# A change to a kernel

A Trainium2 kernel in raw Bass. Each change is traced through the code before it is run; then its result is given, and at the end why.

## The inputs

From the reference program:

~~~python
D_MODEL = 1024
BATCH = 1
SEQ = 256
DEPTH = 1
HEAD_DIM = 64
N_Q_HEADS = 8
N_KV_HEADS = 2
Q_PER_KV = N_Q_HEADS // N_KV_HEADS
ATTN_WIDTH = N_Q_HEADS * HEAD_DIM
KV_WIDTH = N_KV_HEADS * HEAD_DIM
WINDOW = 128
ATTN_BLOCK = WINDOW
ROPE_THETA = 10000.0
CONV_WIDTH = D_MODEL - ATTN_WIDTH
CONV_K = 3
IN_PROJ_WIDTH = ATTN_WIDTH + 2 * KV_WIDTH + 3 * CONV_WIDTH
SPLITS = (ATTN_WIDTH, ATTN_WIDTH + KV_WIDTH, ATTN_WIDTH + 2 * KV_WIDTH,
          ATTN_WIDTH + 2 * KV_WIDTH + CONV_WIDTH, ATTN_WIDTH + 2 * KV_WIDTH + 2 * CONV_WIDTH)
PEER_HEADS = 8
PEER_KEYS = 128
PEER_EXPERTS = PEER_KEYS * PEER_KEYS
PEER_TOPK = 16
PEER_QDIM = 256
PEER_HALF = PEER_QDIM // 2
PEER_CHUNK = 128
N_MOD = 6
EPS = 1e-6
NEG = -1e30
N_META = 16
S5_WIDTH = D_MODEL // 2
S5_GROUP = 16
S5_GROUPS = S5_WIDTH // S5_GROUP
S5_STATE = 64
DT_MIN = 1e-3
DT_MAX = 1e-1
M_HEADS = 4
M_DK = D_MODEL // 8
M_DV = D_MODEL // 4
M_QK_WIDTH = M_HEADS * M_DK
M_V_WIDTH = M_HEADS * M_DV
M_CHUNK = 64
def setup_inputs(seed=0):
    out = dict(first_inputs(seed))
    for name, value in second_inputs(seed + 1).items():
        if name != "x":
            out[name + "_2"] = value
    return out
def setup_inputs(seed=0):
    import zlib
    import numpy as np
    out = dict(_drawn_inputs(seed))
    spreads = {}
    factors = {'norm1_g': 6.857,
     'q_norm_g': 8.0,
     'k_norm_g': 8.0,
     'sinks': 64.0,
     'attn_out_g': 8.0,
     'conv_out_g': 8.0,
     'norm2_g': 8.0,
     'peer_wq': 3.906,
     'peer_subkeys': 3.933,
     'peer_u': 4.337,
     'peer_v': 3.873,
     'qk_conv_b_2': 8.0,
     's5_lambda_re_2': 64.0,
     's5_lambda_im_2': 58.248,
     's5_log_dt_2': 60.952,
     's5_b_re_2': 64.0,
     's5_b_im_2': 64.0,
     's5_c_re_2': 64.0,
     's5_c_im_2': 64.0,
     'm_norm_g_2': 7.803,
     'ln1_b_2': 2.681,
     'b_up_2': 4.607,
     'ln2_b_2': 2.759}
    for name, (base, spread) in spreads.items():
        noise = np.random.default_rng([zlib.crc32(name.encode()), seed]).standard_normal(out[name].shape)
        drawn = base * np.exp(spread * noise) if base else spread * noise
        out[name] = __import__('jax').numpy.asarray(drawn.astype(out[name].dtype))
    for name, factor in factors.items():
        out[name] = (out[name] * factor).astype(out[name].dtype)
    return out
~~~

## The kernel

This version passes the check below. Parts that the changes do not touch are left out, as marked.

~~~python
from contextlib import ExitStack
import math
import numpy as np
import concourse.bass as bass
from concourse import mybir
ALU = mybir.AluOpType
ACT = mybir.ActivationFunctionType
F32 = mybir.dt.float32
U32 = mybir.dt.uint32
I32 = mybir.dt.int32
X = mybir.AxisListType.X
P = 128
D = 1024
KD = D // P
SEQ = 256
TT = SEQ // P
META = 16
LEN = META + SEQ
# ... lines 19 to 29 left out
HEADS, KEYS, TOPK = 8, 128, 16
HP = 2 * HEADS
S5G, S5H, S5P = 32, 16, 64
SI = S5G * S5P // P
MH, DK, DV = 4, 128, 256
# ... lines 35 to 43 left out
RING = 3
# ... lines 45 to 47 left out
NU = 5
NV = 7
ACC = 4
ROUTE = 2 * TOPK
EXPERTS = HEADS * TOPK
# ... lines 53 to 65 left out
    def add(name, w, c, n, k0=0, kt=KD, gs=()):
# ... lines 67 to 74 left out
    for j, nm in enumerate(("cb", "cc", "cu")):
# ... lines 76 to 82 left out
    for nm, c in (("u", U0), ("q2", Q0), ("k2", K0)):
# ... lines 84 to 86 left out
    for nm, c in (("o2", O0), ("gs", GS0), ("gm", GM0)):
# ... lines 88 to 108 left out
GROUP_BANK, GROUP_USE = {}, {}
# ... lines 110 to 119 left out
def build(nc, T, out):
    with ExitStack() as ctx:
        def sb(name, shape, dt=F32):
            return ctx.enter_context(nc.sbuf_tensor(name, shape, dt))
        def sem(name):
            return ctx.enter_context(nc.semaphore(name))
        def over(ap, axis, n):
            ap = ap.unsqueeze(axis)
            shape = list(ap.shape)
            shape[axis] = n
            return ap.broadcast_to(shape)
        ring = sb("weight_ring", [P, RING, CHUNK])
        xres = sb("xres", [P, TT, D])
        featT = sb("featT", [P, KD, LEN])
        hbuf = sb("hbuf", [P, TT, D])
        modr = sb("modr", [P, 6 * D])
        wk = sb("work", [P, 8704])
        G = sb("gathered", [P, GW * D])
        vec = sb("vectors", [P, 4 * D])
        pack = sb("pack", [P, PACK_W])
        ident = sb("ident", [P, P])
        ones = sb("ones", [P, P])
        mask = sb("mask", [P, 2, P])
        causal = sb("causal", [P, P])
# ... lines 144 to 150 stand in the diff
        expert_idx = sb("expert_idx", [P, 2, ROUTE], U32)
        expert_gate = sb("expert_gate", [P, 2, ROUTE])
        bn = sb("bn", [P, TT, 2, 6])
        mv = sb("mean_var", [P, TT + 1, 2])
        dots = sb("dots", [P, TOPK])
# ... lines 156 to 165 left out
        psum = ctx.enter_context(nc.psum_tensor("psum", [P, 8, 512], F32))
        def pk(name):
            a, b = PACK_AT[name]
            return pack[:, a:b]
# ... lines 170 to 172 left out
        S = G[:, 3840:4864].rearrange("p (j k) -> p j k", j=QPK)
# ... lines 174 to 212 left out
        bd = wk[:, 7168:8192].rearrange("p (s n) -> p s n", s=2)
        s5c = wk[:, 8192:8448].rearrange("p (s i) -> p s i", s=16)
        s5k = wk[:, 8448:8464].bitcast(I32)
        turn_b = [mask[:, :, :].rearrange("p b (i n) -> p (b i) n", n=16),
# ... lines 217 to 219 left out
        turn_k = wk[:, 1056:1328].bitcast(I32).rearrange("p (i n) -> p i n", i=SI)
        turn_kf = wk[:, 1328:1600].rearrange("p (i n) -> p i n", i=SI)
        turn_raw = wk[:, 1600:1872].rearrange("p (i n) -> p i n", i=SI)
        turn_a = modr[:, 4248:4792].rearrange("p (s i n) -> p s i n", s=2, i=SI)
# ... lines 224 to 231 stand in the diff
        gs = G[:, 5132:7180].rearrange("p (t n) -> p t n", t=TT)
        gm = G[:, 7180:9228].rearrange("p (t n) -> p t n", t=TT)
        qkT = G[:, 9228:11404].rearrange("p (m n) -> p m n", m=8)
        row_b = G[0:MH, 11404:12220].rearrange("p (s n) -> p s n", s=3)
        num_banks = [psum[:, b:b + 2, 0:DV + 1] for b in (6, 4)]
        QW = 4 * LEN
        s5t = [wk[:, QW * i:QW * (i + 1)].rearrange("p (i n) -> p i n", i=4) for i in range(8)]
        PT = wk[:, 0:3072].rearrange("p (b h n) -> p b h n", b=3, h=MH)
# ... lines 240 to 248 left out
        turned = sem("turned")
# ... lines 250 to 253 left out
        def flag(name):
            if name not in S_:
                S_[name] = sem(name)
            return S_[name]
        def group_wait(eng, name, i):
            g = (name, i)
            eng.wait_ge(bank_full[GROUP_BANK[g]], GROUP_USE[g] + 1)
        def bank_of(name, i):
            return psum[:, GROUP_BANK[(name, i)], :]
        def read_out(ins, name, i):
            ins.then_inc(bank_free[GROUP_BANK[(name, i)]], 1)
# ... lines 265 to 278 left out
        turns = [("ada", i, 0) for i in range(4)]
# ... lines 280 to 282 left out
        for t in range(TT):
            for s in range(NKV):
                turns += [("ada", i, 0) for i in UNIT_ADA[NKV * t + s]]
                turns += [("P", t, 2 * s + b) for b in range(t + 1)]
        turns += [("m", t, 0) for t in range(TT)]
# ... lines 288 to 295 stand in the diff
        turn_no = {u: n for n, u in enumerate(turns)}
        def turn_bank(*u):
            return psum[:, 4 + turn_no[u] % 2, :]
        def turn_wait(eng, *u):
            eng.wait_ge(turned, turn_no[u] + 1)
        def turn_read_wait(eng, *u):
            eng.wait_ge(turn_read, turn_no[u] + 1)
        def read_wait(eng, name, i):
            g = (name, i)
            eng.wait_ge(bank_free[GROUP_BANK[g]], GROUP_USE[g] + 1)
        def summed_wait(eng, t):
            eng.wait_ge(flag("expert_summed"), EXPERTS * (t + 1))
        def tile_range(t):
            return (0 if t == 0 else META + P), META + (t + 1) * P
# ... lines 310 to 312 left out
        def _(sp):
            for c, (_, w, k0, kt, col, n) in enumerate(CHUNKS):
                if c >= RING:
# ... lines 316 to 318 left out
                    elif c - RING in LAST_USE:
                        group_wait(sp, *LAST_USE[c - RING])
                    else:
                        sp.wait_ge(flag("down_used"), c - RING - (len(CHUNKS) - 8) + 1)
                dst = ring[:, c % RING, 0:kt * n].rearrange("p (k n) -> p k n", k=kt)
                src = T[w].rearrange("(k p) n -> p k n", p=P)[:, k0:k0 + kt, col:col + n]
                sp.dma_start(dst, src).then_inc(ring_full[c % RING], 16)
                if c == LAST_WQ + RING:
                    turn_read_wait(sp, "sc", TT - 1, 3)
                    for dst, name in ((ln0_g, "ln0_g_2"), (ln0_b, "ln0_b_2")):
                        sp.dma_start(dst, rowvec(name, 0, D)).then_inc(flag("in_ln0"), 16)
# ... lines 330 to 340 left out
                sp.wait_ge(flag("fin_ready"), t + 1)
                sp.dma_start(out[t * P:(t + 1) * P, :], fin[:, t, :]).then_inc(flag("stored"), 16)
            sp.wait_ge(flag("stored"), 16 * TT)
        @block.gpsimd
# ... lines 345 to 351 stand in the diff
            pool.iota(iota_t[:, :], [[1, LEN]], base=0, channel_multiplier=0,
                      allow_small_or_imprecise_dtypes=True)
            pool.iota(iota16[:, :], [[1, TOPK]], base=0, channel_multiplier=0,
                      allow_small_or_imprecise_dtypes=True)
# ... lines 356 to 358 left out
            pool.affine_select(out=ident[:, :], in_=ident[:, :], compare_op=ALU.not_equal, fill=1.0,
                               base=0, pattern=[[-1, P]], channel_multiplier=1)
            pool.affine_select(out=mask[:, 0, :], in_=mask[:, 0, :], compare_op=ALU.is_gt, fill=NEG,
                               base=0, pattern=[[1, P]], channel_multiplier=-1)
            pool.affine_select(out=mask[:, 1, :], in_=mask[:, 1, :], compare_op=ALU.is_ge, fill=NEG,
                               base=0, pattern=[[-1, P]], channel_multiplier=1)
            pool.affine_select(out=causal[:, :], in_=causal[:, :], compare_op=ALU.is_ge, fill=0.0,
                               base=0, pattern=[[1, P]], channel_multiplier=-1)
# ... lines 367 to 372 stand in the diff
            pool.drain().then_inc(flag("consts"), 1)
            def gather_u(e):
                r, k, slot = e // ROUTE, e % ROUTE, e % NU
# ... lines 376 to 396 left out
            for t in range(3):
                for n in range(2):
                    read_wait(pool, "v2", 3 * n + t)
# ... lines 400 to 404 left out
            for i, (nm, dst) in enumerate((("o2", otok), ("gs", gs), ("gm", gm))):
                for j in range(2 * TT):
                    read_wait(pool, nm, j)
# ... lines 408 to 417 left out
        def _(pe):
            used = [0]
            def begin_turn(*u):
                if turn_no[u] >= 2:
                    pe.wait_ge(turn_read, turn_no[u] - 1)
                return turn_bank(*u)
            def transpose_tile(name, t, src, rows_=P, ready=None):
                for q in range(2):
                    bank = begin_turn(name, t, q)
                    if ready and q == 0:
                        pe.wait_ge(*ready)
                    for j in range(4):
                        k = 4 * q + j
                        last = pe.transpose(bank[:, j * rows_:(j + 1) * rows_],
                                            src[:, k * P:(k + 1) * P], ident[0:rows_, 0:rows_])
                    last.then_inc(turned, 1)
            def next_chunk():
                c = used[0]
                used[0] += 1
# ... lines 437 to 453 stand in the diff
            def ada(i):
                w = next_chunk()
                bank = begin_turn("ada", i, 0)
# ... lines 457 to 460 left out
                last.then_inc(turned, 1)
            def ada_sum(i):
                turn_read_wait(pe, "ada", i, 0)
# ... lines 464 to 471 left out
            def tile_by_tile(name, src, ready, products, turn=None, before=None):
# ... lines 473 to 479 left out
                for t in range(TT):
# ... lines 481 to 484 left out
                    turn_read_wait(pe, name, t, units - 1)
# ... lines 486 to 493 left out
            def first_chunk(name, ready, nm):
                w = next_chunk()
                transpose_tile(name, 0, hbuf[:, 0, :], ready=(flag(ready), 1))
                turn_read_wait(pe, name, 0, 1)
                for t in range(TT):
                    lo, hi = t * P, (t + 1) * P
                    for m in range(4):
                        bank, use = GROUP_BANK[(nm, m)], GROUP_USE[(nm, m)]
                        if t == 0:
                            pe.wait_ge(bank_free[bank], use)
# ... lines 504 to 508 left out
                        if t:
                            last.then_inc(bank_full[bank], 1)
                    if t == 0:
                        turn_read_wait(pe, name, 1, 1)
# ... lines 513 to 522 left out
            for t in range(TT):
# ... lines 524 to 527 left out
                last.then_inc(turned, 1)
# ... lines 529 to 531 left out
            last.then_inc(turned, 1)
# ... lines 533 to 540 left out
            for t in range(TT):
                nk = P * (t + 1)
                for s in range(NKV):
# ... lines 544 to 555 left out
                    for b in range(t + 1):
# ... lines 557 to 560 left out
                        last.then_inc(turned, 1)
                    turn_read_wait(pe, "P", t, 2 * s + t)
# ... lines 563 to 569 left out
            def turn_attention(t):
# ... lines 571 to 575 left out
                last.then_inc(turned, 1)
            tile_by_tile("m", None, None, two_chunks("out1"), turn=turn_attention,
                         before="conv_merged")
            def score_step(b):
                for a in range(4 * b, 4 * b + 4):
                    read_wait(pe, "wq", a)
                for t in range(TT):
# ... lines 583 to 587 left out
                    last.then_inc(turned, 1)
# ... lines 589 to 604 left out
            in2_chunks = {}
            def tile_columns(nm, t):
                if t == 0:
                    in2_chunks[nm] = next_chunk()
                lo, hi = tile_range(t)
                for m in range(4):
                    by_feature(nm + str(t), m, in2_chunks[nm], m, lo, hi)
            for m in range(4, 8):
                read_wait(pe, "wq", m)
# ... lines 614 to 624 left out
            for e in range(EXPERTS):
                sum_expert(EXPERTS + e)
                if e == 40:
                    transpose_tile("meta", 0, xmeta, rows_=META, ready=(flag("meta_ready"), 1))
                    transpose_tile("h0", 0, hbuf[:, 0, :], ready=(flag("h0_ready"), 1))
                    turn_read_wait(pe, "h0", 0, 1)
                if e == 44:
                    in2_chunks["u"] = next_chunk()
                if e in (44, 46, 48, 50):
                    m = (e - 44) // 2
                    by_feature("u0", m, in2_chunks["u"], m, *tile_range(0))
                if e == 60:
                    in2_chunks["q2"] = next_chunk()
# ... lines 638 to 648 stand in the diff
                for k in range(KD):
# ... lines 650 to 695 stand in the diff
            for t in range(TT):
                lo = META + t * P
                pe.transpose(bank[:, MH * (1 + t):MH * (2 + t)], row_b[:, 0, lo:lo + P],
                             ident[0:MH, 0:MH])
                last = pe.transpose(bank[:, MH * (3 + t):MH * (4 + t)], row_b[:, 2, lo:lo + P],
# ... lines 701 to 706 stand in the diff
                                 ident[0:MH, h:h + 1].broadcast_to([MH, P]), row_b[:, 1, META:LEN],
                                 start=True, stop=True)
            last.then_inc(flag("mbc_full"), 1)
# ... lines 710 to 715 left out
            pe.wait_ge(flag("conv2_done"), 1)
# ... lines 717 to 737 left out
            def heads_pair(n):
# ... lines 739 to 741 left out
                elif n == 1:
                    turn_read_wait(pe, "ga", 0, 0)
# ... lines 744 to 779 left out
        def _(act):
            def load(dst, src, name):
                act.dma_start(dst, src).then_inc(flag(name), 16)
# ... lines 783 to 799 left out
            def read_turn(dst, src, *u, func=None, **kw):
                turn_wait(act, *u)
                ins = act.activation(dst, src, func, **kw) if func else act.copy(dst, src)
                ins.then_inc(turn_read, 1)
# ... lines 804 to 820 left out
            def read_group(dst, name, i, n=512, m=P, func=None, **kw):
                group_wait(act, name, i)
                src = bank_of(name, i)[0:m, 0:n]
                ins = act.activation(dst, src, func, **kw) if func else act.copy(dst, src)
                read_out(ins, name, i)
# ... lines 826 to 877 left out
            def keep_rows(t):
                act.wait_ge(flag("h2_ready"), t + 1)
                act.copy(h2_rows[t], hbuf[:, t, :]).then_inc(flag("h2_kept"), 1)
# ... lines 881 to 895 left out
            def turn_tables():
# ... lines 897 to 899 left out
                act.activation(turn_b[1], turn_ang_b[:, 1, :, :], ACT.Sin).then_inc(flag("turn_tab"), 1)
            def weigh_expert(e):
# ... lines 902 to 912 left out
                act.activation(diag[:, e % 8, :], ident[:, :], ACT.Copy,
                               scale=wgt[:, col:col + 1]).then_inc(flag("diag_full"), 1)
            def ln_root(t, name, rows_=P, at=None):
                act.wait_ge(flag(name + "_var"), t + 1)
                at = t if at is None else at
                act.activation(sd[0:rows_, t:t + 1], mv[0:rows_, at, 1:2], ACT.Sqrt,
                               bias=ln_eps_c[0:rows_, :]).then_inc(flag(name + "_sd"), 1)
            def read_columns(nm, t, m):
                lo, hi = tile_range(t)
                if nm == "u":
                    dst = uT[:, m, lo:hi]
                else:
                    dst = qk_in[:, (0 if nm == "q2" else 4) + m, 3 + lo:3 + hi]
                at = 4 * ("u", "q2", "k2").index(nm) + m
                group_wait(act, nm + str(t), m)
                read_out(act.activation(dst, bank_of(nm + str(t), m)[:, 0:hi - lo], ACT.Identity,
                                        bias=pk("b_uqk")[:, at:at + 1]), nm + str(t), m)
# ... lines 930 to 940 left out
            for e in range(EXPERTS):
                weigh_expert(EXPERTS + e)
                if e == 26:
                    act.wait_ge(flag("me_var"), 1)
                    act.activation(sd[0:META, 1:2], mv[0:META, TT, 1:2], ACT.Sqrt,
                                   bias=ln_eps_c[0:META, :]).then_inc(flag("me_sd"), 1)
# ... lines 947 to 959 left out
                if e == 94:
                    act.wait_ge(flag("s5_args"), 1)
                    act.activation(mag, lr, ACT.Exp)
                    act.activation(cosv, thc, ACT.Sin)
# ... lines 964 to 1026 stand in the diff
            act.drain()
            act.activation(enm, gcol[:, 3 * MH:5 * MH], ACT.Exp, scale=-1.0).then_inc(flag("enm"), 1)
            gelu_y(3)
            act.wait_ge(flag("E_args"), 1)
            act.activation(PT[0:META, 0, :, :], PT[0:META, 0, :, :], ACT.Exp)
            act.activation(PT[:, 1, :, :], PT[:, 1, :, :], ACT.Exp)
            act.activation(PT[:, 2, :, P:SEQ], PT[:, 2, :, P:SEQ], ACT.Exp).then_inc(flag("E_exp"), 1)
            for i, dst in enumerate((otok, gs, gm)):
                act.wait_ge(flag("gate_biased"), i + 1)
                act.activation(dst, dst, ACT.Sigmoid).then_inc(flag("gate_sig"), 1)
            def read_glu(z):
                for n in range(2):
                    for t in range(TT):
                        dst = (xres, tmp2)[z][:, t, 512 * n:512 * (n + 1)]
                        read_group(dst, "glu", 4 * z + 2 * n + t, func=(None, ACT.Sigmoid)[z])
            read_glu(0)
            for t in range(TT):
                act.wait_ge(flag("hv_var"), t + 1)
                act.activation(hrs[:, MH * t:MH * (t + 1)], hmv[:, MH * t:MH * (t + 1), 1], ACT.Sqrt,
                               bias=ln_eps_c).then_inc(flag("hv_sd"), 1)
# ... lines 1047 to 1060 left out
        def _(dve):
            def tt(o, a, b, op):
                return dve.tensor_tensor(o, a, b, op)
# ... lines 1064 to 1067 left out
            def stt(o, a, s, b, op0=ALU.mult, op1=ALU.add):
                return dve.scalar_tensor_tensor(out=o, in0=a, scalar=s, in1=b, op0=op0, op1=op1)
# ... lines 1070 to 1090 left out
            dve.tensor_copy(crep, over(c_act, 2, P)).then_inc(flag("crep_ready"), 1)
# ... lines 1092 to 1104 left out
            def add_mod(i):
                group_wait(dve, "ada", i)
# ... lines 1107 to 1359 left out
            def second_input(t):
                dve.drain()
                tt(xres[:, t, :], xres[:, t, :], peer_out, ALU.add)
                dve.drain()
                variance(xres[:, t, :], t, "l0")
                normalise(hbuf[:, t, :], xres[:, t, :], t, ln0_g, ln0_b, "l0", "h0_ready")
# ... lines 1366 to 1442 left out
            def s5_angle_piece(i):
# ... lines 1444 to 1453 left out
                else:
                    which, step = (i - 2) // 7, (i - 2) % 7
                    ang, base, n = angle_sets[which]
# ... lines 1457 to 1477 left out
            def s5_matrix_piece(i):
# ... lines 1479 to 1488 left out
                    tt(bb[:, 3, :, :], bre, fib, ALU.mult)
                else:
                    tt(bd4[r, 0, :, i % 2, :], bb[r, 0, :, :], bb[r, 1, :, :], ALU.subtract)
# ... lines 1492 to 1497 stand in the diff
                dot_expert(EXPERTS + e)
                if e == 1:
                    read_sum(0)
# ... lines 1501 to 1504 left out
                if 96 <= e < 100:
                    s5_factor_piece(e - 96)
                if 100 <= e < 116:
# ... lines 1508 to 1516 stand in the diff
            cre, cim = (bc_raw[:, s, :, :] for s in (2, 3))
            cd4 = cd.rearrange("p s i (g h) -> p s i g h", g=2)
            for g in range(2):
                r = slice(64 * g, 64 * g + 64)
                dve.tensor_copy(cd4[r, 0, :, g, :], cre[r, :, :])
# ... lines 1522 to 1576 stand in the diff
            w = pk("qk_w").rearrange("p (k m) -> p k m", k=4)
            for m in range(8):
                ts(qkT[:, m, :], qk_in[:, m, 0:LEN], w[:, 0, m:m + 1])
            for k in range(1, 4):
                dve.drain()
# ... lines 1582 to 1606 stand in the diff
            for b in range(3):
                nr, lo = (META, 0) if b == 0 else (P, (b - 1) * P)
                for h in range(MH):
                    src = psum[0:nr, 6 + h // 2, (h % 2) * SEQ + lo:(h % 2 + 1) * SEQ]
# ... lines 1611 to 1624 left out
            for b in range(3):
                nr, lo = (META, 0) if b == 0 else (P, (b - 1) * P)
                for hh in range(2):
                    dve.wait_ge(flag("st_full"), n + 1)
                    src = psum[0:nr, 6 + n % 2, :].rearrange("p (h n) -> p h n", h=2)[:, :, lo:SEQ]
                    dst = PT[0:nr, b, 2 * hh:2 * hh + 2, lo:SEQ]
                    stt(dst, src, DK ** -0.5, dst, ALU.mult, ALU.mult).then_inc(flag("st_read"), 1)
# ... lines 1632 to 1661 left out
            for t in range(TT):
# ... lines 1663 to 1670 left out
                tt(hm[:, t, :], hm[:, t, :], otok[:, t, :], ALU.mult).then_inc(flag("hm_ready"), 1)
# ... lines 1672 to 1678 left out
            for t in range(TT):
                for n in range(2):
                    i = TT * n + t
                    sl = slice(512 * n, 512 * (n + 1))
                    group_wait(dve, "mo", i)
# ... lines 1684 to 1764 left out
~~~

## The check

Each version is built for the chip and then run in the instruction-level simulator with its race detector on. The run must end, and the outputs must be finite and agree with the reference within bounds. A version can fail by a data race, a semaphore race, a deadlock, NaN or inf, wrong values, a read of memory that it has not written, or a refusal by the build. The simulator fills memory that was never written with NaN and refuses most reads of bytes that still belong to an earlier tile.

## Change 1, to the kernel above

~~~diff
--- before.py
+++ after.py
@@ -144,7 +144,7 @@
         iota_t = sb("iota_t", [P, LEN])
         quarter_rows = sb("quarter_rows", [P, P])
         iota16 = sb("iota16", [P, TOPK])
-        zeros = sb("zeros", [P, P])
+        meta_rows = sb("meta_rows", [P, META])
         rope_t = sb("rope_t", [P, 4, TT, HD // 2])
         inv_freq = sb("inv_freq", [P, HD // 2])
         uT = sb("uT", [P, 4, LEN])
@@ -224,8 +224,9 @@
         bdT = modr[:, 0:1024].rearrange("p (s q n) -> p s q n", s=2, q=4)
         cd = modr[:, 1024:2048].rearrange("p (s i n) -> p s i n", s=2, i=SI)
         qk_in = modr[:, 2048:4248].rearrange("p (m n) -> p m n", m=8)
-        gyT = modr[:, 2048:3072].rearrange("p (m n) -> p m n", m=4)
-        row_a = modr[0:MH, 5120:5936].rearrange("p (s n) -> p s n", s=3)
+        gyT = uT[:, :, META:LEN]
+        row_a = modr[0:MH, 4792:5608].rearrange("p (s n) -> p s n", s=3)
+        meta_part = modr[:, 5632:6144]
         vtok = G[:, 0:3 * MH * (DV + 1)].rearrange("p (t h n) -> p t h n", t=3, h=MH)
         vals_of = vtok[:, :, :, 0:DV]
         otok = G[:, 3084:5132].rearrange("p (t n) -> p t n", t=TT)
@@ -288,8 +289,9 @@
         turns += [("h2", t, q) for t in range(TT) for q in range(2)]
         turns += [("sc", t, b) for b in range(STEPS // TT) for t in range(TT)]
         turns += [("meta", 0, q) for q in range(2)]
-        turns += [("h0", t, q) for t in range(TT) for q in range(2)]
-        turns += [("if", c, 0) for c in range(2)] + [("bd", c, 0) for c in range(2)]
+        turns += [("h0", 0, q) for q in range(2)] + [("bd", c, 0) for c in range(2)]
+        turns += [("h0", 1, q) for q in range(2)] + [("if", c, 0) for c in range(2)]
+        turns += [("vm", n, 0) for n in range(2)]
         turns += [("ga", 0, 0)]
         for nm in ("hm", "mix", "hb"):
             turns += [(nm, t, q) for t in range(TT) for q in range(2)]
@@ -345,7 +347,6 @@
         def _(pool):
             pool.memset(ident[:, :], 0.0)
             pool.memset(ones[:, :], 1.0)
-            pool.memset(zeros[:, :], 0.0)
             pool.memset(mask[:, :, :], 0.0)
             pool.memset(causal[:, :], 1.0)
             pool.memset(quarter_rows[:, :], 0.0)
@@ -367,6 +368,12 @@
             for j in range(4):
                 pool.drain()
                 pool.memset(quarter_rows[32 * j:32 * j + 1, :], 1.0)
+            pool.drain()
+            pool.tensor_tensor(meta_rows[:, :], ident[:, 0:META], ident[:, 32:32 + META], ALU.add)
+            for j in (2, 3):
+                pool.drain()
+                pool.tensor_tensor(meta_rows[:, :], meta_rows[:, :], ident[:, 32 * j:32 * j + META],
+                                   ALU.add)
             pool.drain()
             pool.memset(eps_c, EPS)
             pool.memset(ln_eps_c, LN_EPS)
@@ -437,17 +444,19 @@
                 pe.wait_ge(ring_full[c % RING], 16 * (c // RING + 1))
                 kt, n = CHUNKS[c][3], CHUNKS[c][5]
                 return ring[:, c % RING, 0:kt * n].rearrange("p (k n) -> p k n", k=kt)
-            def group(name, i, lhs, rhs, kt, m, n):
+            def group(name, i, lhs, rhs, kt, m, n, mid=None):
                 bank, use = GROUP_BANK[(name, i)], GROUP_USE[(name, i)]
                 if use:
                     pe.wait_ge(bank_free[bank], use)
                 for k in range(kt):
                     last = pe.matmul(psum[0:m, bank, 0:n], lhs(k), rhs(k),
                                      start=(k == 0), stop=(k == kt - 1))
+                    if mid and k == kt // 2 - 1:
+                        mid()
                 last.then_inc(bank_full[bank], 1)
-            def by_token(name, i, t, w, src, n=512, col=0, kt=KD, base=0, m=P):
+            def by_token(name, i, t, w, src, n=512, col=0, kt=KD, base=0, m=P, mid=None):
                 group(name, i, lambda k: src[:, k, base + t * P:base + t * P + m],
-                      lambda k: w[:, k, col:col + n], kt, m, n)
+                      lambda k: w[:, k, col:col + n], kt, m, n, mid)
             def by_feature(name, i, w, m, lo, hi):
                 group(name, i, lambda k: w[:, k, m * P:(m + 1) * P], lambda k: featT[:, k, lo:hi],
                       KD, P, hi - lo)
@@ -638,11 +647,47 @@
                 if e in (60, 62, 64, 66):
                     m = (e - 60) // 2
                     by_feature("q20", m, in2_chunks["q2"], m, *tile_range(0))
+            pe.wait_ge(flag("bd_ready"), 1)
+            for c in range(2):
+                bank = begin_turn("bd", c, 0)
+                for q in range(4):
+                    last = pe.transpose(bank[:, q * P:(q + 1) * P], bd[:, c, q * P:(q + 1) * P],
+                                        ident[:, :])
+                last.then_inc(turned, 1)
             tile_columns("k2", 0)
             transpose_tile("h0", 1, hbuf[:, 1, :], ready=(flag("h0_ready"), 2))
             turn_read_wait(pe, "h0", 1, 1)
-            for nm in ("u", "q2", "k2"):
-                tile_columns(nm, 1)
+            def s5_in(q, i):
+                if i == 0:
+                    read_wait(pe, "u1", q)
+                    if q == 0:
+                        turn_read_wait(pe, "bd", 1, 0)
+                    else:
+                        pe.wait_ge(flag("y_read"), q - 1)
+                for c in range(2):
+                    n = 8 * q + 2 * i + c
+                    if n >= 2:
+                        pe.wait_ge(flag("bu_read"), n - 1)
+                    pe.matmul(psum[:, 6 + c, 0:LEN], bdT[32 * i:32 * i + 32, c, q, :],
+                              uT[32 * i:32 * i + 32, q, :], start=True,
+                              stop=True).then_inc(flag("bu_full"), 1)
+            def s5_out(q):
+                if q < 3:
+                    pe.wait_ge(flag("bu_read"), 8 * (q + 2))
+                pe.wait_ge(flag("state_ready"), q + 1)
+                for i in range(4):
+                    for c in range(2):
+                        last = pe.matmul(psum[32 * i:32 * i + 32, 6, 0:SEQ], cd[:, c, 4 * q + i, :],
+                                         s5t[2 + c][:, i, META:LEN], start=(c == 0), stop=(c == 1))
+                last.then_inc(flag("y_full"), 1)
+            lo1, hi1 = tile_range(1)
+            for m in range(4):
+                by_feature("u1", m, in2_chunks["u"], m, lo1, hi1)
+            for m in range(4):
+                s5_in(0, m)
+                by_feature("q21", m, in2_chunks["q2"], m, lo1, hi1)
+            for m in range(4):
+                by_feature("k21", m, in2_chunks["k2"], m, lo1, hi1)
             pe.wait_ge(flag("in_if"), 32)
             for c in range(2):
                 bank = begin_turn("if", c, 0)
@@ -650,46 +695,50 @@
                     last = pe.matmul(bank[0:MH, 0:LEN], w_if[:, k, MH * c:MH * (c + 1)], featT[:, k, :],
                                      start=(k == 0), stop=(k == KD - 1))
                 last.then_inc(turned, 1)
-            pe.wait_ge(flag("bd_ready"), 1)
-            for c in range(2):
-                bank = begin_turn("bd", c, 0)
-                for q in range(4):
-                    last = pe.transpose(bank[:, q * P:(q + 1) * P], bd[:, c, q * P:(q + 1) * P],
-                                        ident[:, :])
+            def meta_parts(n, w):
+                bank = begin_turn("vm", n, 0)
+                for c in range(2):
+                    for j in range(4):
+                        last = pe.matmul(bank[32 * j:32 * j + 32, :], featT[:, 2 * j + c, 0:32],
+                                         w[:, 2 * j + c, :], start=(c == 0), stop=(c == 1))
                 last.then_inc(turned, 1)
-            def s5_in(q):
-                read_wait(pe, "u1", q)
-                turn_read_wait(pe, "bd", 1, 0)
-                if q:
-                    pe.wait_ge(flag("y_read"), q)
-                for i in range(4):
-                    for c in range(2):
-                        n = 8 * q + 2 * i + c
-                        if n >= 2:
-                            pe.wait_ge(flag("bu_read"), n - 1)
-                        pe.matmul(psum[:, 6 + c, 0:LEN], bdT[32 * i:32 * i + 32, c, q, :],
-                                  uT[32 * i:32 * i + 32, q, :], start=True,
-                                  stop=True).then_inc(flag("bu_full"), 1)
-            def s5_out(q):
-                pe.wait_ge(flag("state_ready"), q + 1)
-                for i in range(4):
-                    for c in range(2):
-                        last = pe.matmul(psum[32 * i:32 * i + 32, 6, 0:SEQ], cd[:, c, 4 * q + i, :],
-                                         s5t[4 + c][:, i, META:LEN], start=(c == 0), stop=(c == 1))
-                last.then_inc(flag("y_full"), 1)
-            s5_in(0)
-            for n in range(2):
-                w = next_chunk()
-                by_token("v2", 3 * n, 0, w, featT, m=META)
-                for t in range(TT):
-                    by_token("v2", 3 * n + 1 + t, t, w, featT, base=META)
-            for q, nm in enumerate(("o2", "gs", "gm")):
-                s5_out(q)
-                s5_in(q + 1)
-                for n in range(2):
-                    w = next_chunk()
-                    for t in range(TT):
-                        by_token(nm, TT * n + t, t, w, featT, base=META)
+            def meta_sum(n):
+                turn_read_wait(pe, "vm", n, 0)
+                group("v2", 3 * n, lambda k: meta_rows[:, :], lambda k: meta_part, 1, META, 512)
+            w = next_chunk()
+            meta_parts(0, w)
+            s5_in(1, 0)
+            by_token("v2", 1, 0, w, featT, base=META, mid=lambda: s5_in(1, 1))
+            meta_sum(0)
+            s5_in(1, 2)
+            by_token("v2", 2, 1, w, featT, base=META, mid=lambda: s5_in(1, 3))
+            s5_out(0)
+            w = next_chunk()
+            meta_parts(1, w)
+            by_token("v2", 4, 0, w, featT, base=META)
+            meta_sum(1)
+            by_token("v2", 5, 1, w, featT, base=META)
+            w = next_chunk()
+            s5_in(2, 0)
+            by_token("o2", 0, 0, w, featT, base=META, mid=lambda: s5_in(2, 1))
+            s5_in(2, 2)
+            by_token("o2", 1, 1, w, featT, base=META, mid=lambda: s5_in(2, 3))
+            s5_out(1)
+            w = next_chunk()
+            by_token("o2", 2, 0, w, featT, base=META)
+            by_token("o2", 3, 1, w, featT, base=META)
+            w = next_chunk()
+            s5_in(3, 0)
+            by_token("gs", 0, 0, w, featT, base=META, mid=lambda: s5_in(3, 1))
+            s5_in(3, 2)
+            by_token("gs", 1, 1, w, featT, base=META, mid=lambda: s5_in(3, 3))
+            s5_out(2)
+            w = next_chunk()
+            by_token("gs", 2, 0, w, featT, base=META)
+            by_token("gs", 3, 1, w, featT, base=META)
+            w = next_chunk()
+            by_token("gm", 0, 0, w, featT, base=META)
+            by_token("gm", 1, 1, w, featT, base=META)
             pe.wait_ge(flag("rows_ready"), 1)
             bank = begin_turn("ga", 0, 0)
             pe.transpose(bank[0:META, 0:MH], row_b[:, 0, 0:META], ident[0:MH, 0:MH])
@@ -701,6 +750,9 @@
                                     ident[0:MH, 0:MH])
             last.then_inc(turned, 1)
             s5_out(3)
+            w = next_chunk()
+            by_token("gm", 2, 0, w, featT, base=META)
+            by_token("gm", 3, 1, w, featT, base=META)
             pe.wait_ge(flag("y_read"), 4)
             for h in range(MH):
                 last = pe.matmul(psum[:, 6 + h // 2, (h % 2) * SEQ:(h % 2 + 1) * SEQ],
@@ -964,63 +1016,92 @@
                     act.activation(sinv, thk, ACT.Sin).then_inc(flag("s5_tab"), 1)
                 if e == 117:
                     turn_tables()
+            for c in range(2):
+                read_turn(bdT[:, c, :, :], turn_bank("bd", c, 0).rearrange("p (q n) -> p q n", q=4),
+                          "bd", c, 0)
             ln_root(1, "l0")
             for m in range(4):
                 read_columns("k2", 0, m)
             to_features("h0", 1, META + P)
+            def s5_read(q, i):
+                if q and i == 0:
+                    act.wait_ge(flag("bu_taken"), q)
+                for c in range(2):
+                    act.wait_ge(flag("bu_full"), 8 * q + 2 * i + c + 1)
+                    act.copy(s5t[6 + c][:, i, :], psum[:, 6 + c, 0:LEN]).then_inc(flag("bu_read"), 1)
             for m in range(4):
                 read_columns("u", 1, m)
-            for nm in ("q2", "k2"):
-                for m in range(4):
-                    read_columns(nm, 1, m)
+            for m in range(4):
+                s5_read(0, m)
+                read_columns("q2", 1, m)
+            for m in range(4):
+                read_columns("k2", 1, m)
             act.wait_ge(flag("in_if"), 32)
             for c in range(2):
                 read_turn(row_a[:, c, :], turn_bank("if", c, 0)[0:MH, 0:LEN], "if", c, 0,
                           func=ACT.Identity, bias=b_if[:, c:c + 1])
-            for c in range(2):
-                read_turn(bdT[:, c, :, :], turn_bank("bd", c, 0).rearrange("p (q n) -> p q n", q=4),
-                          "bd", c, 0)
-            def s5_read(q):
-                if q:
-                    act.wait_ge(flag("state_ready"), q)
-                for i in range(4):
-                    for c in range(2):
-                        act.wait_ge(flag("bu_full"), 8 * q + 2 * i + c + 1)
-                        act.copy(s5t[6 + c][:, i, :], psum[:, 6 + c, 0:LEN]).then_inc(flag("bu_read"), 1)
             def gelu_y(q):
                 act.wait_ge(flag("y_read"), q + 1)
                 act.activation(gyT[:, q, :], gyT[:, q, :], ACT.Gelu_apprx_tanh).then_inc(
                     flag("gy_ready"), 1)
-            def read_tokens(name, dst):
-                for n in range(2):
-                    for t in range(TT):
-                        read_group(dst[:, t, 512 * n:512 * (n + 1)], name, TT * n + t)
-            s5_read(0)
-            for n in range(2):
-                for t in range(3):
-                    m = META if t == 0 else P
-                    group_wait(act, "v2", 3 * n + t)
-                    src = bank_of("v2", 3 * n + t)[0:m, :].rearrange("p (h n) -> p h n", h=2)
-                    read_out(act.copy(vals_of[0:m, t, 2 * n:2 * n + 2, :], src), "v2", 3 * n + t)
-            s5_read(1)
-            act.wait_ge(flag("conv2_y"), 1)
-            for m in range(8):
-                last = act.activation(qkT[:, m, :], qkT[:, m, :], ACT.Silu, bias=pk("qk_b")[:, m:m + 1])
-            last.then_inc(flag("conv2_done"), 1)
+            def read_value(i):
+                n, t = i // 3, i % 3
+                m = META if t == 0 else P
+                group_wait(act, "v2", i)
+                src = bank_of("v2", i)[0:m, :].rearrange("p (h n) -> p h n", h=2)
+                read_out(act.copy(vals_of[0:m, t, 2 * n:2 * n + 2, :], src), "v2", i)
+            def read_meta_parts(n):
+                if n:
+                    group_wait(act, "v2", 3 * (n - 1))
+                read_turn(meta_part, turn_bank("vm", n, 0), "vm", n, 0)
+            def read_token(name, dst, i):
+                n, t = i // TT, i % TT
+                read_group(dst[:, t, 512 * n:512 * (n + 1)], name, i)
+            read_meta_parts(0)
+            s5_read(1, 0)
+            s5_read(1, 1)
+            read_value(1)
+            read_value(0)
+            s5_read(1, 2)
+            s5_read(1, 3)
+            read_value(2)
+            read_meta_parts(1)
+            read_value(4)
+            read_value(3)
             turn_read_wait(act, "if", 1, 0)
             act.activation(row_a[:, 2, :], row_a[:, 1, :], ACT.Abs)
             act.drain()
             act.activation(row_a[:, 2, :], row_a[:, 2, :], ACT.Exp, scale=-1.0)
             act.drain()
             act.activation(row_a[:, 2, :], row_a[:, 2, :], ACT.Ln, bias=1.0).then_inc(flag("ln_done"), 1)
-            read_tokens("o2", otok)
-            s5_read(2)
+            read_value(5)
+            s5_read(2, 0)
+            s5_read(2, 1)
+            read_token("o2", otok, 0)
+            s5_read(2, 2)
+            s5_read(2, 3)
+            read_token("o2", otok, 1)
+            read_token("o2", otok, 2)
+            read_token("o2", otok, 3)
+            s5_read(3, 0)
+            s5_read(3, 1)
+            read_token("gs", gs, 0)
+            s5_read(3, 2)
+            s5_read(3, 3)
+            read_token("gs", gs, 1)
             gelu_y(0)
             gelu_y(1)
-            read_tokens("gs", gs)
-            s5_read(3)
+            read_token("gs", gs, 2)
+            read_token("gs", gs, 3)
             gelu_y(2)
-            read_tokens("gm", gm)
+            read_token("gm", gm, 0)
+            read_token("gm", gm, 1)
+            act.wait_ge(flag("conv2_y"), 1)
+            for m in range(8):
+                last = act.activation(qkT[:, m, :], qkT[:, m, :], ACT.Silu, bias=pk("qk_b")[:, m:m + 1])
+            last.then_inc(flag("conv2_done"), 1)
+            read_token("gm", gm, 2)
+            read_token("gm", gm, 3)
             turn_wait(act, "ga", 0, 0)
             act.copy(gcol[0:META, 0:MH], turn_bank("ga", 0, 0)[0:META, 0:MH])
             act.copy(gcol[:, MH:5 * MH], turn_bank("ga", 0, 0)[:, MH:5 * MH]).then_inc(turn_read, 1)
@@ -1492,6 +1573,26 @@
                     last = tt(bd4[r, 1, :, i % 2, :], bb[r, 2, :, :], bb[r, 3, :, :], ALU.add)
                     if i == 3:
                         last.then_inc(flag("bd_ready"), 1)
+            def table_piece(q, i):
+                a, b = (s5t[2], s5t[3]) if q == 0 else (s5t[4], s5t[5])
+                r = slice(4 * q, 4 * q + 4)
+                def prod(o, ca, cb):
+                    tt(o.rearrange("p i (a b) -> p i a b", b=16), over(turn_a[:, ca, r, :], 3, 16),
+                       over(turn_b[cb][:, r, :], 2, 17), ALU.mult)
+                if i == 0:
+                    if q == 0:
+                        dve.wait_ge(flag("turn_tab"), 1)
+                    prod(a, 0, 0)
+                elif i == 1:
+                    prod(b, 1, 1)
+                elif i == 2:
+                    tt(s5t[0], a, b, ALU.subtract)
+                elif i == 3:
+                    prod(a, 1, 0)
+                elif i == 4:
+                    prod(b, 0, 1)
+                elif i == 5:
+                    tt(s5t[1], a, b, ALU.add)
             for e in range(EXPERTS):
                 dot_expert(e)
             for e in range(EXPERTS):
@@ -1508,9 +1609,11 @@
                     s5_angle_piece(e - 100)
                 if 116 <= e < 120:
                     s5_matrix_piece(e - 116)
+                if 120 <= e < 126:
+                    table_piece(0, e - 120)
             read_sum(1)
+            second_input(1)
             dve.memset(vtok[:, :, :, DV:DV + 1], 1.0)
-            second_input(1)
             dve.memset(qk_in[:, :, 0:3], 0.0)
             dve.memset(cd, 0.0)
             dve.drain()
@@ -1522,55 +1625,68 @@
                 ts(cd4[r, 1, :, g, :], cim[r, :, :], -1.0)
             dve.drain()
             def tables(q):
-                if q == 0:
-                    dve.wait_ge(flag("turn_tab"), 1)
-                a, b = s5t[2], s5t[3]
-                r = slice(4 * q, 4 * q + 4)
-                def prod(o, ca, cb):
-                    tt(o.rearrange("p i (a b) -> p i a b", b=16), over(turn_a[:, ca, r, :], 3, 16),
-                       over(turn_b[cb][:, r, :], 2, 17), ALU.mult)
-                prod(a, 0, 0)
-                prod(b, 1, 1)
-                dve.drain()
-                tt(s5t[0], a, b, ALU.subtract)
-                dve.drain()
-                prod(a, 1, 0)
-                prod(b, 0, 1)
-                dve.drain()
-                tt(s5t[1], a, b, ALU.add)
-                dve.drain()
+                for i in range(6):
+                    table_piece(q, i)
+                    if i in (1, 2, 4, 5):
+                        dve.drain()
+            cos, sin = s5t[0], s5t[1]
+            a, b, zr, zi, bur, bui = s5t[2:8]
             def s5_quad(q):
                 dve.wait_ge(flag("bu_read"), 8 * q + 8)
-                cos, sin = s5t[0], s5t[1]
-                a, b = s5t[2], s5t[3]
-                def turn(re, im, sign):
-                    o1, o2 = (ALU.add, ALU.subtract) if sign < 0 else (ALU.subtract, ALU.add)
-                    tt(a, cos, re, ALU.mult)
-                    tt(b, sin, im, ALU.mult)
-                    dve.drain()
-                    tt(s5t[4], a, b, o1)
-                    dve.drain()
-                    tt(a, cos, im, ALU.mult)
-                    tt(b, sin, re, ALU.mult)
-                    dve.drain()
-                    last = tt(s5t[5], a, b, o2)
-                    dve.drain()
-                    return last
-                turn(s5t[6], s5t[7], -1)
+                tt(a, cos, bur, ALU.mult)
+                tt(b, sin, bui, ALU.mult)
+                dve.drain()
+                tt(zr, a, b, ALU.add)
+                dve.drain()
+                tt(a, cos, bui, ALU.mult)
+                tt(b, sin, bur, ALU.mult).then_inc(flag("bu_taken"), 1)
+                dve.drain()
+                tt(zi, a, b, ALU.subtract)
+                dve.drain()
                 for i in range(4):
                     r = s5_mag[:, 4 * q + i:4 * q + i + 1].broadcast_to([P, LEN])
-                    for c in range(2):
-                        dve.tensor_tensor_scan(s5t[6 + c][:, i, :], r, s5t[4 + c][:, i, :], 0.0,
-                                               ALU.mult, ALU.add)
-                dve.drain()
-                turn(s5t[6], s5t[7], 1)
-                dve.engine_nop().then_inc(flag("state_ready"), 1)
+                    for z in (zr, zi):
+                        dve.tensor_tensor_scan(z[:, i, :], r, z[:, i, :], 0.0, ALU.mult, ALU.add)
+                dve.drain()
+                tt(a, cos, zr, ALU.mult)
+                tt(b, sin, zi, ALU.mult)
+                dve.drain()
+                tt(a, a, b, ALU.subtract)
+                dve.drain()
+                tt(b, cos, zi, ALU.mult)
+                tt(zr, sin, zr, ALU.mult)
+                dve.drain()
+                tt(b, b, zr, ALU.add).then_inc(flag("state_ready"), 1)
             def s5_y(q):
                 dve.wait_ge(flag("y_full"), q + 1)
-                stt(gyT[:, q, :], uT[:, q, META:LEN], pk("s5_d")[:, q:q + 1],
+                stt(gyT[:, q, :], gyT[:, q, :], pk("s5_d")[:, q:q + 1],
                     psum[:, 6, 0:SEQ]).then_inc(flag("y_read"), 1)
-            tables(0)
             s5_quad(0)
+            dve.drain()
+            tables(1)
+            s5_y(0)
+            s5_quad(1)
+            dve.drain()
+            tables(2)
+            dve.wait_ge(flag("ln_done"), 1)
+            li, f, l1p = (row_a[:, i, :] for i in range(3))
+            ra, rM, rN = (row_b[:, i, :] for i in range(3))
+            stt(f, f, 0.0, l1p, ALU.min, ALU.subtract)
+            dve.drain()
+            dve.tensor_tensor_scan(rN, ones[0:MH, 0:1].broadcast_to([MH, LEN]), f, 0.0, ALU.mult, ALU.add)
+            dve.drain()
+            tt(ra, li, rN, ALU.subtract)
+            dve.drain()
+            dve.tensor_tensor_scan(rM, ones[0:MH, 0:1].broadcast_to([MH, LEN]), ra, 0.0, ALU.mult, ALU.max)
+            dve.drain()
+            tt(rN, rN, rM, ALU.add).then_inc(flag("rows_ready"), 1)
+            s5_y(1)
+            s5_quad(2)
+            dve.drain()
+            tables(3)
+            s5_y(2)
+            s5_quad(3)
+            dve.drain()
             for m in range(4):
                 read_wait(dve, "q21", m)
                 read_wait(dve, "k21", m)
@@ -1582,25 +1698,6 @@
                 for m in range(8):
                     stt(qkT[:, m, :], qk_in[:, m, k:k + LEN], w[:, k, m:m + 1], qkT[:, m, :])
             dve.drain().then_inc(flag("conv2_y"), 1)
-            s5_y(0)
-            for q in range(1, 3):
-                tables(q)
-                s5_quad(q)
-                s5_y(q)
-            tables(3)
-            dve.wait_ge(flag("ln_done"), 1)
-            li, f, l1p = (row_a[:, i, :] for i in range(3))
-            ra, rM, rN = (row_b[:, i, :] for i in range(3))
-            stt(f, f, 0.0, l1p, ALU.min, ALU.subtract)
-            dve.drain()
-            dve.tensor_tensor_scan(rN, ones[0:MH, 0:1].broadcast_to([MH, LEN]), f, 0.0, ALU.mult, ALU.add)
-            dve.drain()
-            tt(ra, li, rN, ALU.subtract)
-            dve.drain()
-            dve.tensor_tensor_scan(rM, ones[0:MH, 0:1].broadcast_to([MH, LEN]), ra, 0.0, ALU.mult, ALU.max)
-            dve.drain()
-            tt(rN, rN, rM, ALU.add).then_inc(flag("rows_ready"), 1)
-            s5_quad(3)
             s5_y(3)
             dve.wait_ge(flag("mbc_full"), 1)
             dve.wait_ge(flag("enm"), 1)
~~~

### Trace

1. Hunks in order.
- `zeros` [P,128] is replaced by `meta_rows` [P,16].
- `gyT` moves onto `uT[:, :, META:LEN]`, `row_a` moves to modr 4792:5608, and `meta_part` is new at modr 5632:6144.
- `turns` gets bd before h0 tile 1, and vm after if.
- Pool builds `meta_rows`.
- `group` and `by_token` gain `mid`.
- PE reorders bd, u1, q21, k21, v2, o2, gs and gm, splits the s5 work and adds vm.
- ACT is reordered to match.
- DVE spreads `table_piece` over e=120..125, swaps the vtok memset with `second_input(1)`, rewrites `s5_quad`, and moves the conv and row work.

2. `meta_rows`: after a drain, Pool adds ident columns 0:16, 32:48, 64:80 and 96:112. Row 32j+m therefore has its 1 in column m. All operands are fp32 in SBUF, and a drain stands between the in-place adds. `pool.drain().then_inc(flag("consts"), 1)` follows. Space shrinks. Any other user of `zeros` would be in omitted lines; none is printed.

3. vm arithmetic: for j=0..3, chunks 2j and 2j+1 of `featT[:, k, 0:32]` accumulate into partitions 32j:32j+32 of a turn bank. The Trainium skill's PSUM page makes the zero region the bank times the written quadrants, so each j's `start` clears only its own quadrant. The final matmul is [128,16] by [128,512] and sums the four partials for the 16 meta tokens. Rows 16..31 of each quadrant hold finite tile-0 features and are multiplied by 0. The value is right.

4. Turn order. PE: h0 0, bd 0, bd 1, h0 1, if 0, if 1, vm 0, vm 1, ga. ACT after its loop: bd 0, bd 1, h0 1, if, vm 0, vm 1, ga. Both match the list. Overwriting `meta_part` for n=1 waits on `group_wait(act, "v2", 0)`, so the first meta sum has been read by PE.

5. Groups v2 are issued 1,0,2,4,3,5. Does this break per-bank order? The bank table is omitted. If it deals four banks in listed order, 0 and 4 share one, 1 and 5 another, and each pair keeps its order; ACT reads 1,0,2,4,3,5, the same as the issue. The last uses of the two weight chunks remain groups 2 and 5, so ring reuse waits long enough.

6. s5 banks 6 and 7. s5_in(0): n=2 waits bu_read 1, n=7 waits 6. s5_in(1,0): n=8 waits 7, n=9 waits 8, and y_read>=0 is vacuous, but y(0) is not yet issued. `s5_out(0)` waits bu_read 16, so bank 6 is free. s5_in(2,0) waits y_read 1, s5_out(1) waits bu_read 24, s5_in(3,0) waits y_read 2, s5_out(2) waits 32. s5_out(3) has no bu wait; state_ready 4 comes from DVE after `s5_y(2)` and after reading bu 32. Bank 6 is free there too.

7. Deadlock in the mid calls? During v2 group 1, PE stops at n=10 for bu_read 9. ACT does `s5_read(1,0)` before `read_value(1)`, and it needs bu_taken 1 from quad 0, which needs only bu_read 8. PE can proceed. n=12 needs 11, given by `s5_read(1,1)`. n=15 needs 14, given by the first reads of `s5_read(1,3)` and `s5_read(1,2)`. In the q=2 round, bu_taken 2 needs quad 1, after `s5_y(0)`, which needs s5_out(0), issued before the o2 chunk. The DVE wait on ln_done is met by ACT before `s5_read(2,0)`. The q=3 round needs bu_taken 3 after `s5_y(1)`, and s5_out(1) precedes it. No cycle.

8. Tail: `conv2_y` comes after quad 3, before `s5_y(3)`. ACT waits for it before gm 2 and 3; PE has ga and s5_out(3) before gm 2. DVE needs nothing from ACT beyond bu_read 32 and the q21/k21 reads. Then y_full 4, y_read 4 and mbc_full follow. It ends.

9. `s5_quad` values: zr = cos·bur + sin·bui, zi = cos·bui − sin·bur, the same signs as before. After the scans, a = cos·zr − sin·zi, b = cos·zi + sin·zr. `zr` is overwritten by `tt(zr, sin, zr)` only after a drain. The in-place scan has identical input and output positions. PE reads `s5t[2 + c]`, matching a and b.

10. Does DVE overwrite a or b while PE reads them? tables(1) uses s5t[4] and s5t[5] as scratch and writes only 0 and 1. The next write of a is in `s5_quad(1)`, behind `s5_y(0)` with y_full 1. `bu_taken` rides on the last of two reads, and the skill gives VectorE strict FIFO. From q=1 on, ACT writes s5t[6] and s5t[7] only behind it.

11. `gyT` over `uT`: quarter q is overwritten after y_full q+1, when s5_in(q) has long completed on PE. The gelu waits y_read. The old overlap with `qk_in` is gone, so conv can run later. `row_a` and `meta_part` are written after h0 tile 1 has gone through DVE, later than `read_sum(1)`, and start past `turn_a`'s end at 4792.

12. `bdT` (modr 0:1024) is now written before `second_input(1)` ends. bd_ready orders it after DVE e=119. Another later reader or writer of those columns would be in omitted lines.

13. `table_piece` in the loop writes wk 2176:4352 at e=120,121 and 0:1088 at e=122. Printed scratch there, `turn_k` to `turn_raw` at 1056:1872, is finished at e=115. Homes of `bc_raw`, `peer_out` and `h2_rows` are omitted; if one lay in 0:4352 values would be lost, but no printed line puts it there. Between pieces stands `dot_expert`, the spacing the matrix pieces use between their `bb` writes and reads; what separates them exactly is omitted.

14. The new in-loop wait: DVE at e=120 waits turn_tab 1, raised by ACT after `weigh_expert(EXPERTS + 117)`. If weighing goes expert by expert, dots to 117 are issued and it is met. If it goes by blocks of 16, ACT would need dot 127 and DVE would stop. Lines 902 to 912 are omitted. `diag[:, e % 8, :]` and `wgt[:, col:col + 1]` show one diag per call and do not show a block wait.

15. Weighing: every printed semaphore chain, bank handover and formula closes. The riskiest new access is the early table work, ordered by `dve.wait_ge(flag("turn_tab"), 1)`; its unseen neighbours leave a possible deadlock or overlap. Forecast: the version passes.

Verdict before the run: it passes the check (chance of passing: 74 in 100).

### Result

The version passed the check. It also gave the right result on a Trainium2 chip.

## Why change 1 passed

A near version failed with a data race:

~~~text
RaceCondition: Single-core race (core 0)
READ(modr) without proper synchronization with prior op WRITE(modr) which is Activation instruction #978, but this READ is only synchronized with Activation instructions through #976.
Prior Instruction I-7595 : ACT Activation wait:S[y_read]>=1 out=[dt.float32@modr_set+2048:[[6144, 128], [1, 256]]] in=[dt.float32@modr_set+2048:[[6144, 128], [1, 256]], 0, 1, 0] func=ActivationFunctionType.Gelu_apprx_tanh  update:S[gy_ready]++1
[cut]
~~~

From that version to this one:

~~~diff
--- before.py
+++ after.py
@@ -225,5 +225,5 @@
         cd = modr[:, 1024:2048].rearrange("p (s i n) -> p s i n", s=2, i=SI)
         qk_in = modr[:, 2048:4248].rearrange("p (m n) -> p m n", m=8)
-        gyT = modr[:, 2048:3072].rearrange("p (m n) -> p m n", m=4)
+        gyT = uT[:, :, META:LEN]
         row_a = modr[0:MH, 4792:5608].rearrange("p (s n) -> p s n", s=3)
         meta_part = modr[:, 5632:6144]
@@ -1660,5 +1660,5 @@
             def s5_y(q):
                 dve.wait_ge(flag("y_full"), q + 1)
-                stt(gyT[:, q, :], uT[:, q, META:LEN], pk("s5_d")[:, q:q + 1],
+                stt(gyT[:, q, :], gyT[:, q, :], pk("s5_d")[:, q:q + 1],
                     psum[:, 6, 0:SEQ]).then_inc(flag("y_read"), 1)
             s5_quad(0)
~~~

The pass could most easily have broken where the convolution moved. The DVE block that reads `qk_in` (modr 2048:4248) now runs after `s5_quad(3)`. By then `s5_y(0)` to `s5_y(2)` have written their quarters, and `gelu_y(0)` waits only for `y_read`.

In the near version `gyT` was modr 2048:3072, inside `qk_in`. Its message names the ACT Gelu write at modr+2048, 256 wide, under `wait:S[y_read]>=1`. That is `gelu_y(0)`. The later modr read is not named; likely it is the convolution's read of `qk_in`. By the code, `s5_y` would also have overwritten those inputs first (not run as a value test).

Here `gyT = uT[:, :, META:LEN]` removes the overlap. Quarter q of `uT` is free by then: `s5_in(q)` reads it on PE, `s5_out(q)` follows on PE and raises `y_full`, and `s5_y(q)` waits for `q + 1`. The Trainium skill's TensorE page says matmuls complete in program order. `s5_y` then reads and writes `gyT[:, q, :]` at the same positions.

The kernel before the change kept the overlap safely, because the convolution and its drain stood before `s5_y(0)`. The deciding rule is from the code: an alias lasts only while its old readers finish first.

The trace in hindsight. Step 11 decided it: it names the lost `qk_in` overlap and closes the `uT` reuse with `y_full`. It does not discuss the in-place operand of `s5_y`.

Step 7 is false in "given by the first reads of `s5_read(1,3)` and `s5_read(1,2)`": `bu_read` 13 and 14 both come from `s5_read(1,2)`, and `s5_read(1,3)` gives 15 and 16. The absence of a cycle still stands.

Step 5 guessed the bank table, and steps 12 to 14 rested on left-out lines. The pass settles for the simulator that the group order, the early tables and the `turn_tab` wait neither race nor hang. The chip gave the right result too.

To carry over. When a block of reads moves later in a kernel, list every view that shares its buffer's columns and check that each write through them still waits for those reads, or that the view has moved to bytes whose last reader is already ordered.
